# A change to a kernel

A Trainium2 kernel in Tile. Each change is traced through the code before it is run; then its result is given, and at the end why.

## The inputs

From the reference program:

~~~python
D_MODEL = 1024
BATCH = 1
SEQ = 1024
DEPTH = 1
D_MIX = D_MODEL
D_RWKV = D_MIX // 2
D_CONV = D_MIX - D_RWKV
HEAD_DIM = 64
N_RWKV_HEADS = D_RWKV // HEAD_DIM
N_CONV_GROUPS = D_CONV // HEAD_DIM
W_LORA = 32
A_LORA = 32
V_LORA = 32
G_LORA = 96
CONV_WIDTH = 31
FFN_CONV_WIDTH = 3
D_FF = 2816
GLU_COLS = 2 * D_CONV
RWKV_COLS = 3 * D_RWKV + W_LORA + A_LORA + G_LORA
COLS_FIRST = GLU_COLS + RWKV_COLS
COLS_REST = COLS_FIRST + V_LORA
RMS_EPS = 1e-6
LN_EPS = 1e-5
GN_EPS = 64e-5
kernel_name = "rwkv7_conformer_hymba_convffn_trunk"
_drawn_inputs = setup_inputs
def setup_inputs(seed: int = 0) -> dict:
    key = jax.random.key(seed)
    ks = iter(jax.random.split(key, 40))
    f32 = jnp.float32
    def nrm(shape, scale):
        return jax.random.normal(next(ks), shape, f32) * scale
    def unif(shape, lo, hi):
        return jax.random.uniform(next(ks), shape, f32, lo, hi)
    L, Lr = DEPTH, DEPTH - 1
    return {
        "x": nrm((BATCH, SEQ, D_MODEL), 1.0),
        "w_in_first": nrm((D_MODEL, COLS_FIRST), D_MODEL ** -0.5),
        "mu_first": unif((RWKV_COLS,), 0.0, 1.0),
        "w_in_rest": nrm((Lr, D_MODEL, COLS_REST), D_MODEL ** -0.5),
        "mu_rest": unif((Lr, RWKV_COLS + V_LORA), 0.0, 1.0),
        "vres_v0": nrm((Lr, D_RWKV), 0.5),
        "vres_up": nrm((Lr, V_LORA, D_RWKV), 0.1),
        "decay_w0": unif((L, D_RWKV), -6.0, 1.0),
        "decay_up": nrm((L, W_LORA, D_RWKV), 0.1),
        "iclr_a0": nrm((L, D_RWKV), 0.5),
        "iclr_up": nrm((L, A_LORA, D_RWKV), 0.1),
        "gate_up": nrm((L, G_LORA, D_RWKV), G_LORA ** -0.5),
        "k_k": 0.85 + nrm((L, D_RWKV), 0.05),
        "k_a": 1.0 + nrm((L, D_RWKV), 0.05),
        "r_k": nrm((L, N_RWKV_HEADS, HEAD_DIM), 0.1),
        "lnx_g": 1.0 + nrm((L, D_RWKV), 0.05),
        "lnx_b": nrm((L, D_RWKV), 0.01),
        "cconv_w": nrm((L, CONV_WIDTH, D_CONV), CONV_WIDTH ** -0.5),
        "cconv_b": nrm((L, D_CONV), 0.01),
        "cln_g": 1.0 + nrm((L, D_CONV), 0.05),
        "cln_b": nrm((L, D_CONV), 0.01),
        "w_out": nrm((L, D_MIX, D_MODEL), D_MIX ** -0.5),
        "norm_pre_mix": 1.0 + nrm((L, D_MODEL), 0.05),
        "norm_post_mix": 1.0 + nrm((L, D_MODEL), 0.05),
        "norm_pre_ffn": 1.0 + nrm((L, D_MODEL), 0.05),
        "norm_post_ffn": 1.0 + nrm((L, D_MODEL), 0.05),
        "ffn_up": nrm((L, D_MODEL, 2 * D_FF), D_MODEL ** -0.5),
        "ffn_conv_w": nrm((L, FFN_CONV_WIDTH, 2 * D_FF), FFN_CONV_WIDTH ** -0.5),
        "ffn_conv_b": nrm((L, 2 * D_FF), 0.01),
        "ffn_down": nrm((L, D_FF, D_MODEL), D_FF ** -0.5),
    }
def setup_inputs(seed=0):
    import zlib
    import numpy as np
    out = dict(_drawn_inputs(seed))
    spreads = {}
    factors = {'decay_up': 3.732, 'lnx_b': 8.0, 'cconv_b': 4.803, 'cln_b': 8.0, 'ffn_conv_b': 7.022}
    for name, (base, spread) in spreads.items():
        noise = np.random.default_rng([zlib.crc32(name.encode()), seed]).standard_normal(out[name].shape)
        drawn = base * np.exp(spread * noise) if base else spread * noise
        out[name] = __import__('jax').numpy.asarray(drawn.astype(out[name].dtype))
    for name, factor in factors.items():
        out[name] = (out[name] * factor).astype(out[name].dtype)
    return out
~~~

## The kernel

This version passes the check below. Parts that the changes do not touch are left out, as marked.

~~~python
import math
from contextlib import ExitStack, contextmanager
from itertools import cycle
from types import SimpleNamespace
import numpy as np
import concourse.bacc as bacc
import concourse.bass as bass
import concourse.mybir as mybir
import concourse.tile as tile
from concourse.bass_utils import run_bass_kernel_spmd
F32 = mybir.dt.float32
F32R = mybir.dt.float32r
BF16 = mybir.dt.bfloat16
AF = mybir.ActivationFunctionType
ALU = mybir.AluOpType
AX = mybir.AxisListType
PSUM = bass.MemoryType.PSUM
DRAM = bass.MemoryType.DRAM
P = 128
SEQ = 1024
D = 1024
KT = D // P
HALF = 512
QUARTER = 256
CH = 64
NCH = QUARTER // CH
NH = 8
D_RWKV = 512
D_CONV = 512
W_LORA = 32
A_LORA = 32
G_LORA = 96
CONV_W = 31
D_FF = 2816
FT = D_FF // P
HT = FT // 2
GLU = 2 * D_CONV
RMS_EPS = 1e-6
LN_EPS = 1e-5
GN_EPS = 64e-5
HELD = 5
DECAY = math.exp(-0.5)
BUFS = {"v": 2, "gd": 1, "pt": 6, "kk": 1, "l8": 5, "ca": 6, "ck": 6, "r": 2,
        "mixr": 1, "co": 4, "po": 1, "c": 4, "t2": 2}
EARLY, KEPT = 12, 8
JOINT = 10
PLAIN = FT - JOINT
PRIO = {"first": -1000, "top": 100000, "rwkv": 1000, "norm": 200000, "conv": 300000, "proj": 400000}
PARAMS = [
# ... lines 50 to 52 left out
    ("pre_mix", 8), ("pre_ffn", 8), ("cw", 4 * CONV_W),
    ("fw", 3 * 2 * FT), ("fb", 2 * FT),
]
POFF = {}
# ... lines 57 to 60 left out
NPAR = _o
CONSTS = [("ident", 128), ("blk", 128), ("mask", 65), ("scan", 256)]
COFF = {}
# ... lines 64 to 67 left out
NCONST = _o
def constants():
    c = np.zeros((P, NCONST), np.float32)
    def put(name, v):
        c[:, COFF[name][0]:COFF[name][1]] = v
    i = np.arange(P)
    put("ident", np.eye(P))
    put("blk", (i[:, None] // 64) == (i[None, :] // 64))
    put("mask", (i[:, None] % CH) <= np.arange(-1, CH)[None, :])
    put("scan", (np.arange(QUARTER) % CH != 0)[None, :])
    return c
class Trunk:
    def __init__(self, ctx, tc, a):
        self.ctx, self.tc, self.nc, self.a = ctx, tc, tc.nc, a
        self.at = dict(PRIO)
        self.n = 0
        self.low_pool = True
    def nm(self, s):
        self.n += 1
        return f"{s}_{self.n}"
    @contextmanager
    def stream(self, name):
        old, self.tc.cur_priority = self.tc.cur_priority, self.at[name]
        yield
        self.at[name], self.tc.cur_priority = self.tc.cur_priority, old
    def bank(self, tag="pb"):
        return self.psum.tile([P, 512], F32, tag=tag, bufs=self.banks[tag], name=self.nm(tag))
    def tl(self, tag, shape, dt=F32):
        return self.mix.tile(shape, dt, tag=tag, bufs=BUFS[tag], name=self.nm(tag))
    def par(self, name, j, n=P):
        c = POFF[name] + j
        return self.params[:n, c:c + 1]
    def con(self, name):
        return self.const[:, COFF[name][0]:COFF[name][1]]
    def mm(self, out, lhsT, rhs, start=True, stop=True, skip=False):
        return self.nc.tensor.matmul(out, lhsT, rhs, start=start, stop=stop, skip_group_check=skip)
    def after(self, i, first):
        self.tc.add_manual_dep(
            i.ins, first.ins.name,
            mybir.DependencyInfo(mybir.DependencyClass.NoSync, mybir.DependencyReason.DATA),
            reason="the bank's first matmul clears it")
    def chain(self, ins):
        for a, b in zip(ins, ins[1:]):
            self.after(b, a)
    def transpose(self, out, in_, n=P):
        self.nc.tensor.transpose(out, in_, self.con("ident")[:n, :n])
    def rstd(self, out, ssum, scale, eps, tag="var"):
        n = out.shape[1]
        v = self.small.tile([P, 8], F32, tag=tag, bufs=2, name=self.nm("var"))
        self.nc.vector.tensor_scalar(v[:, :n], ssum, scale, eps, ALU.mult, ALU.add)
        self.nc.gpsimd.tensor_tensor(out, v[:, :n], self.mhalf[:, :n], ALU.pow)
    def split(self, hi, lo, src, pool=False):
        eng = self.nc.gpsimd if pool else self.nc.vector
        return self.nc.scalar.copy(hi, src), eng.tensor_tensor(lo, src, hi.bitcast(F32), ALU.subtract)
    def weight(self, src, shape, home=None, held=None, kept=None):
        with self.tc.high_priority():
            raw = (self.f2p.tile(shape, F32, tag="f2", name=self.nm("wr")) if held is self.hp else
                   self.wp.tile(shape, F32, tag="wr", bufs=3, name=self.nm("wr")))
# ... lines 126 to 128 left out
            elif home:
                hi, lo = (home[0].tile(shape, F32R, tag=t, bufs=BUFS[t], name=self.nm("wm")) for t in home[1:])
            else:
                hi, lo = (self.wp.tile(shape, F32R, tag=t, bufs=2, name=self.nm(t)) for t in ("wh", "wl"))
# ... lines 133 to 140 left out
    def setup(self):
        nc, tc, ctx, a = self.nc, self.tc, self.ctx, self.a
        pool = lambda name, **kw: ctx.enter_context(tc.tile_pool(name=name, bufs=1, **kw))
        self.cp = pool("const")
        self.small = ctx.enter_context(tc.tile_pool(name="small", bufs=4))
        self.wp = ctx.enter_context(tc.tile_pool(name="wp", bufs=1))
        self.hp = ctx.enter_context(tc.tile_pool(name="hp", bufs=2 * KT))
# ... lines 148 to 151 left out
        self.params = cp.tile([P, NPAR], F32, name="params")
        self.const = cp.tile([P, NCONST], F32, name="const")
# ... lines 154 to 157 left out
        self.mhalf = cp.tile([P, 8], F32, name="mhalf")
        nc.gpsimd.memset(self.mhalf, -0.5)
        self.mixd = self.dp.tile([SEQ, D], F32, name="mixd")
        self.early = self.dp.tile([EARLY, P, HALF], F32, name="early")
        self.x1d = self.dp.tile([SEQ, D], F32, name="x1d")
        self.ssq = cp.tile([P, 8, 4], F32, name="ssq")
        self.lows = self.dp.tile([22, 2, P, 4, P], F32, name="lows")
        self.sums = self.dp.tile([4, HT, P, 512], F32, name="sums")
        self.plain = self.dp.tile([PLAIN, P, HALF], F32, name="plain")
        self.usums = self.dp.tile([4, P, 512], F32, name="usums")
        self.ecarry = cp.tile([P, 2, EARLY, 2], F32, name="ecarry")
    def setup_mixer(self, ctx):
        nc, tc, a = self.nc, self.tc, self.a
        pool = lambda name, bufs=1: ctx.enter_context(tc.tile_pool(name=name, bufs=bufs))
        cp = pool("mconst")
        self.mix = pool("mix")
        self.banks = {"pb": 2, "pc": 1, "pe": 2}
        self.xs = [self.psum.tile([P, 512], F32, name=f"xs{g}") for g in range(2)]
        self.wa = cp.tile([P, HALF], F32, name="wa")
        self.dw = cp.tile([P, 16 + 1024], F32, name="dw")
        nc.gpsimd.memset(self.dw[0:64, 528:1040], 0.0)
        self.Y = self.psum.tile([P, 512], F32, name="Y")
        self.lora = cp.tile([G_LORA, D_RWKV], F32, name="lora")
        nc.sync.dma_start(self.lora, a["lora"][:G_LORA, 2])
        self.lw = cp.tile([96, 2, D_RWKV], F32R, name="lw")
        for e in range(2):
            raw = self.wp.tile([P, D_RWKV], F32, tag="wr", bufs=3, name=self.nm("wr"))
            nc.sync.dma_start(raw, a["lora"][:, e])
            nc.scalar.copy(self.lw[:, e], raw[0:96])
            low = self.lw[64:96, e]
            nc.gpsimd.tensor_tensor(low, raw[64:96], low.bitcast(F32), ALU.subtract)
        self.lx = cp.tile([96, 2, QUARTER], F32R, name="lx")
        n = POFF["k_k"]
        self.omu = cp.tile([P, n], F32, name="omu")
        nc.vector.tensor_scalar(self.omu, self.params[:, :n], -1.0, 1.0, ALU.mult, ALU.add)
        self.hw0 = cp.tile([P, 8], F32, name="hw0")
        nc.vector.tensor_scalar(self.hw0, self.params[:, POFF["w0"]:POFF["w0"] + 8], 0.5, None, ALU.mult)
        self.ka = cp.tile([P, 8], F32, name="ka")
        ka = self.params[:, POFF["k_a"]:POFF["k_a"] + 4]
        nc.vector.tensor_scalar(self.ka[:, 0:4], ka, 0.5, None, ALU.mult)
        nc.vector.tensor_scalar(self.ka[:, 4:8], ka, -0.5, 1.0, ALU.mult, ALU.add)
        cw = self.params[:, POFF["cw"]:POFF["cw"] + 4 * CONV_W]
        nc.vector.tensor_scalar(cw, cw, 0.5, None, ALU.mult)
        self.carry = cp.tile([P, n], F32, name="carry")
        self.ccarry = cp.tile([P, 4, CONV_W - 1], F32, name="ccarry")
    def channels(self, rows, gname, hs, toks, tags=("pn",), diags=None):
        nc = self.nc
        n = len(rows) * P
# ... lines 206 to 222 left out
    def pair(self, what, pool):
        return tuple(pool.tile([P, HALF], F32R, tag="h", name=self.nm(what)) for _ in range(2))
    def pairs(self, what, pool=None):
        return [self.pair(what, pool or self.hp) for _ in range(KT)]
    def load_rows(self, h, rows):
        for t, row in enumerate(rows):
            rs = slice(h * HALF + t * P, h * HALF + (t + 1) * P)
            for j in range(2):
                self.nc.sync.dma_start(row[j], self.a["x"][rs, j * 512:(j + 1) * 512])
    def norm_rows(self, rows):
        nc = self.nc
        for t, row in enumerate(rows):
            ss = self.small.tile([P, 4], F32, tag="ss", name=self.nm("ss"))
            if t % 2:
                bs = self.small.tile([P, 4, 6], F32, tag="gn", bufs=3, name=self.nm("bs"))[:, 0:2]
# ... lines 238 to 248 left out
            nc.vector.tensor_scalar(row[1], row[1], ss[:, 3:4], None, ALU.mult)
    def project(self, src, m, hs, halves=False, kept=None):
        ps = self.bank()
        low = lambda j: kept and (kept[0], self.lows[kept[1], j, :, :, :m])
        if halves:
            ws = [self.weight(src[j], [P, 4, m], kept=low(j)) for j in range(2)]
            for ts in (slice(0, 256), slice(256, 512)):
                for k in range(KT):
                    (wh, wl), (hi, lo) = ws[k // 4], hs[k]
                    self.mm(ps[:m, ts], wh[:, k % 4], hi[:, ts], start=k == 0, stop=False)
                    self.mm(ps[:m, ts], wh[:, k % 4], lo[:, ts], start=False, stop=False)
                    self.mm(ps[:m, ts], wl[:, k % 4], hi[:, ts], start=False, stop=k == KT - 1)
            return ps
        for j in range(2):
            wh, wl = self.weight(src[j], [P, 4, m], kept=low(j))
            for kk in range(4):
                hi, lo = hs[4 * j + kk]
                first, last = j == 0 and kk == 0, j == 1 and kk == 3
                self.mm(ps[:m], wh[:, kk], hi, start=first, stop=False)
                self.mm(ps[:m], wh[:, kk], lo, start=False, stop=False)
                self.mm(ps[:m], wl[:, kk], hi, start=False, stop=last)
        return ps
    def shift(self, ps, out, mu, h, n=P):
        nc = self.nc
        m = self.params[:n, mu:mu + 1]
        with self.tc.high_priority():
            nc.scalar.activation(out, ps[:n], AF.Copy, scale=self.omu[:n, mu:mu + 1])
            if h == 1:
                nc.vector.scalar_tensor_tensor(
                    out[:, 0:1], self.carry[:n, mu:mu + 1], m, out[:, 0:1], ALU.mult, ALU.add)
            else:
                nc.vector.tensor_copy(self.carry[:n, mu:mu + 1], ps[:n, HALF - 1:HALF])
            nc.vector.scalar_tensor_tensor(
                out[:, 1:], ps[:n, :HALF - 1], m, out[:, 1:], ALU.mult, ALU.add)
    def wa_in(self, h, hs, st):
        nc = self.nc
        ps = self.project(self.a["w_wa"], 64, hs, kept=(h, 21))
        wa = self.wa[0:64]
        self.shift(ps, wa, POFF["mu_wa"], h, 64)
        nc.scalar.activation(wa[:W_LORA], wa[:W_LORA], AF.Tanh)
        st["wa"] = wa
    def gate_in(self, h, hs, st):
        nc = self.nc
        ps = self.project(self.a["w_g"], G_LORA, hs, kept=(h, 20))
        g = self.tl("gd", [G_LORA, HALF])
        self.shift(ps, g, POFF["mu_g"], h, G_LORA)
        nc.scalar.activation(g, g, AF.Tanh, scale=0.5)
        nc.vector.tensor_scalar(g, g, 0.5, 0.5, ALU.mult, ALU.add)
        st["g"] = g
    def rkv_in(self, h, hs, st, name):
        name, pp = name
        j = "rkv".index(name)
        if name == "v":
            t = self.tl("v", [P, 2, HALF])
        else:
            t = self.row("row", 4).rearrange("p (l t) -> p l t", l=2)
        for l in range(2):
            i = 4 * j + 2 * pp + l
            ps = self.project(self.a["w_in"][i], P, hs, h == 0 and name == "k" and pp == l == 0, (h, i))
            self.shift(ps, t[:, l], POFF["mu_r"] + i, h)
        st[name, pp] = t
# ... lines 310 to 329 left out
    def conv(self, st, i):
        nc = self.nc
        c, co, acc = st["c", i], self.tl("co", [P, HALF]), self.bank("pc")
        st["co", i] = co
        w = lambda j: self.par("cw", i * CONV_W + j)
        nc.scalar.activation(acc, c[:, :HALF], AF.Identity, scale=w(0), bias=self.par("cb", i))
        for j in range(1, CONV_W):
            out = co if j == CONV_W - 1 else acc
            nc.vector.scalar_tensor_tensor(out, c[:, j:j + HALF], w(j), acc, ALU.mult, ALU.add)
    def conv_norm(self, st):
        nc = self.nc
        co = [st["co", i] for i in range(4)]
        for t in range(4):
            sl = slice(t * P, (t + 1) * P)
            ps = self.bank("pc")
            for i in range(4):
                self.transpose(ps[:, i * P:(i + 1) * P], co[i][:, sl])
            bs = self.small.tile([P, 6], F32, tag="cs", name=self.nm("bs"))
            nc.vector.bn_stats(bs, ps)
            mv = self.small.tile([P, 4], F32, tag="cs", name=self.nm("mv"))
            nc.vector.bn_aggr(mv[:, 0:2], bs)
            self.rstd(mv[:, 2:3], mv[:, 1:2], 1.0, LN_EPS, "cv")
            xn = self.tl("t2", [P, D_CONV])
            nc.vector.tensor_scalar(xn, ps, mv[:, 0:1], mv[:, 2:3], ALU.subtract, ALU.mult)
            ps = self.bank("pc")
            for i in range(4):
                self.transpose(ps[:, i * P:(i + 1) * P], xn[:, i * P:(i + 1) * P])
            for i in range(4):
                st["normed"] = nc.scalar.activation(co[i][:, sl], ps[:, i * P:(i + 1) * P], AF.Silu,
                                     bias=self.par("cln_b", i), scale=self.par("cln_g", i))
    def elementwise(self, w):
# ... lines 361 to 367 left out
        w.GE = self.small.tile([P, NCH, NH], F32, tag="GE", bufs=2, name=self.nm("GE"))
# ... lines 369 to 385 left out
        for pp in range(2):
# ... lines 387 to 410 left out
            gd = self.small.tile([P, 2 * NCH], F32, tag="gd", bufs=4, name=self.nm("gd"))
# ... lines 412 to 430 left out
    def scores(self, w, j):
        nc = self.nc
        AR, BK = w.AR, w.BK
# ... lines 434 to 437 left out
        for c in (2 * j, 2 * j + 1):
            CA = self.tl("ca", [P, NH, CH])
# ... lines 440 to 449 left out
    def keys(self, w):
# ... lines 451 to 455 left out
        for c in range(NCH):
# ... lines 457 to 459 left out
            CK = self.tl("ck", [P, NH, CH])
# ... lines 461 to 468 left out
    def bonus(self, w):
        nc = self.nc
        for pp in range(2):
            bo = self.bank("pe")
            b = w.bon[pp]
            self.mm(bo, self.con("blk"), b.rearrange("p l t -> p (l t)"))
            nc.vector.tensor_tensor(b, bo.rearrange("p (l t) -> p l t", l=2),
                                    w.st["v", pp][:, :, w.off:w.off + QUARTER], ALU.mult)
    def inverses(self, w):
# ... lines 478 to 487 left out
        for j in range(1, 15):
            n = 15 - j
            tmp = self.small.tile([P, 56], F32, tag="sub", bufs=1, name=self.nm("sub"))
# ... lines 491 to 494 left out
    def merge(self, w):
# ... lines 496 to 508 left out
        ps = self.bank("pe")
        U = NCH * NH
# ... lines 511 to 536 left out
        def second(c, ps, tm, u):
            return self.mm(ps[0:32, u * 32:(u + 1) * 32], tm[:, u], RT[32:64, 8 * c + u, 32:64])
        def done(c, ps):
            us = slice(8 * c, 8 * c + 8)
            nc.scalar.copy(RT[0:32, us, 32:64], heads(ps[0:32, 0:256]))
            if c % 2:
                cs = slice(c - 1, c + 1)
                for hd in range(2):
                    w.merged = nc.scalar.copy(lv[64:128, hd, :, cs], w.AR[64 * hd:64 * hd + 64, :, cs, 0])
# ... lines 546 to 564 left out
    def values(self, w, c):
        R = w.R[c]
        for g in range(2):
            ps = self.xs[g][0:64, 256:512]
            for l in range(2):
                self.transpose(ps[:, l * P:(l + 1) * P],
                               w.st["v", g][:, l, w.off + c * CH:w.off + (c + 1) * CH])
            self.nc.scalar.copy(R[0:64, 4 * g:4 * g + 4], ps.rearrange("p (h t) -> p h t", h=4))
    def recurrence(self, w, c, mixr, last):
# ... lines 574 to 587 left out
        XG = []
        for g, gs in enumerate(groups):
            x = self.small.tile([P, 4, CH], F32, tag="XG", bufs=2, name=self.nm("XG"))
# ... lines 591 to 615 left out
    def finish(self, w, j, mixr):
# ... lines 617 to 621 left out
        s = self.small.tile([P, 3, 4, 2], F32, tag="gn", name=self.nm("gn"), bufs=3)
# ... lines 623 to 631 left out
        ps, gp = self.bank("pe"), self.bank("pe")
# ... lines 633 to 645 left out
    def w_out(self, h, mixr, co, behind=None):
        nc = self.nc
        if h == 0:
            acts = self.pairs("m")
        else:
            acts = []
            for _ in range(2):
                two = [self.tl("l8", [P, 4, HALF], F32R) for _ in range(2)]
                acts += [tuple(b[:, k] for b in two) for k in range(4)]
        with ExitStack() as gate:
            if behind is not None:
                gate.enter_context(self.tc.issue_after(behind.ins))
            for k in range(KT):
                self.split(*acts[k], mixr[:, k] if k < 4 else co[k - 4])
        def evac(ch, pss, post):
            for b, ps in enumerate(pss):
                o = self.tl("t2", [P, 512])
                with self.tc.high_priority():
                    nc.vector.tensor_tensor(
                        o.rearrange("p (t c) -> p t c", t=2), ps.rearrange("p (t c) -> p t c", t=2),
                        post.unsqueeze(1).broadcast_to([P, 2, 256]), ALU.mult)
                    for t in range(2):
                        tt = 4 * h + 2 * b + t
                        c = slice(t * 256, (t + 1) * 256)
                        nc.scalar.activation(ps[:, c], ps[:, c], AF.Square, accum_out=self.ssq[:, tt, ch:ch + 1])
                r = h * HALF + b * 256
                nc.sync.dma_start(
                    self.mixd[r:r + 256, ch * 256:(ch + 1) * 256].rearrange("(t p) c -> p t c", t=2),
                    o.rearrange("p (t c) -> p t c", t=2))
        for ch in range(4):
            post = self.tl("po", [P, 256])
            nc.sync.dma_start(post, self.a["post_mix"][:, ch * 256:(ch + 1) * 256].broadcast_to([P, 256]))
            pss = self.xs if ch == 1 else [self.bank("pe" if h and ch == 2 else "pb") for _ in range(2)]
            for k2 in range(KT // 2):
                wh, wl = self.weight(self.a["w_out"][ch, k2], [P, 2, 256], (self.mix, "ca", "ck") if h else None)
                for t in range(4):
                    for kk in range(2):
                        k = 2 * k2 + kk
                        hi, lo = acts[k]
                        s = slice(t * P, (t + 1) * P)
                        out = pss[t // 2][:, (t % 2) * 256:(t % 2 + 1) * 256]
                        start = k == 0 and t % 2 == 0
                        i = self.mm(out, hi[:, s], wh[:, kk], start=start, stop=False, skip=True)
                        if start:
                            first = i
                        elif k == 0 and kk == 0:
                            self.after(i, first)
                        self.mm(out, hi[:, s], wl[:, kk], start=False, stop=False, skip=True)
                        self.mm(out, lo[:, s], wh[:, kk], start=False, stop=k == KT - 1, skip=True)
            evac(ch, pss, post)
    def setup_ffn(self, ctx):
        nc, tc = self.nc, self.tc
        pool = lambda name, bufs=1: ctx.enter_context(tc.tile_pool(name=name, bufs=bufs))
        cp = pool("fconst")
        self.turn = cycle([lambda: self.xs[0], lambda: self.xs[1]]
                          + [lambda t=t: Trunk.bank(self, t) for t in ("pe", "pe", "pb", "pb")])
        self.bank = lambda tag="pb": self.Y if tag == "pn2" else Trunk.bank(self, "pc") if tag == "pn" else next(self.turn)()
        self.nrowp = pool("nrowp")
        self.ap = pool("actp", 2 * (FT - KT) - KEPT)
        self.h1p = pool("h1p", 2 * KT)
        self.tp = pool("tp", 8)
        self.f2p = pool("f2p", 6)
        self.post_ffn = cp.tile([P, D], F32, name="post_ffn")
        nc.sync.dma_start(self.post_ffn, self.a["post_ffn"].broadcast_to([P, D]))
        self.fcarry = cp.tile([P, 2, FT, 2], F32, name="fcarry")
        self.fss = cp.tile([P, 8, 2], F32, name="fss")
    def row(self, tag, n):
        return (self.rowp if tag == "row" else self.nrowp).tile([P, D], F32, tag=tag, bufs=n, name=self.nm(tag))
    def norm_ffn(self, h, row, piece, hs, ahead=2, tags=("pn",), dg=None, pool=None):
# ... lines 715 to 717 left out
        def channels(tp):
            if not tp:
                hs.extend(self.pairs("f", pool))
            ts = slice(2 * tp, 2 * tp + 2)
            self.channels(rows[ts], "pre_ffn", hs, slice(tp * 256, (tp + 1) * 256), tags, diags[ts] or None)
        r = self.small.tile([P, 8], F32, tag="nr", bufs=1, name=self.nm("nr"))
        sf = self.small.tile([P, 4, 4], F32, tag="sf", bufs=1, name=self.nm("sf"))
        nc.vector.tensor_reduce(r[:, 0:4], self.ssq[:, 4 * h:4 * h + 4], AX.X, ALU.add)
        self.rstd(r[:, 4:8], r[:, 0:4], 1.0 / D, RMS_EPS)
        for t in range(4):
# ... lines 728 to 743 left out
            else:
                nc.vector.tensor_scalar(dg[:, t], self.con("ident"), s[:, 3:4], None, ALU.mult)
                diags.append(dg[:, t])
            rows.append((x[:, :512], x[:, 512:]))
            yield
        channels(1)
    def taps(self, h, i, br, ps, acc):
        nc = self.nc
        ch = br * FT + i
        carry = (self.ecarry if i < EARLY else self.fcarry)[:, br, i]
        w = lambda j: self.par("fw", j * 2 * FT + ch)
        with self.tc.high_priority():
            nc.scalar.activation(acc, ps, AF.Identity, scale=w(2), bias=self.par("fb", ch))
            if h == 0:
                nc.scalar.copy(carry, ps[:, HALF - 2:])
            else:
                for c, k, j in ((0, 1, 1), (0, 0, 0), (1, 1, 0)):
                    a = acc[:, c:c + 1]
                    nc.scalar.activation(a, carry[:, k:k + 1], AF.Identity, scale=w(j), bias=a)
            for j in (1, 0):
                o = 2 - j
                nc.vector.scalar_tensor_tensor(acc[:, o:], ps[:, :HALF - o], w(j), acc[:, o:], ALU.mult, ALU.add)
    def ffn_pair(self, h, hs, i, temp, out=None):
        nc = self.nc
        accs = []
        for br in range(2):
            ps = self.project(self.a["ffn_up"][br * FT + i], P, hs)
            accs.append(temp())
            self.taps(h, i, br, ps, accs[br])
        nc.scalar.activation(accs[0], accs[0], AF.Gelu_apprx_tanh)
        out = accs[0] if out is None else out
        self.gated = nc.vector.tensor_tensor(out, accs[0], accs[1], ALU.mult)
        return out
    def beside(self, *parts):
        with ExitStack() as gate:
            for mark in (self.gated, self.low, self.load):
                gate.enter_context(self.tc.issue_after(mark.ins))
            for p in parts:
                next(p, None)
    def four(self, ps, w, hs, start, stop):
        wh, wl = w
        for k, (hi, lo) in enumerate(hs):
            self.mm(ps, wh[:, k], hi, start=start and k == 0, stop=False, skip=True)
            self.mm(ps, wh[:, k], lo, start=False, stop=False, skip=True)
            self.mm(ps, wl[:, k], hi, start=False, stop=stop and k == 3, skip=True)
    def gates(self, hs, acts, firsts, side):
        nc = self.nc
        old = []
        def second(i, ps, act):
            self.four(ps, self.weight(self.a["ffn_up"][i, 1], [P, 4, P]), hs[4:], False, True)
            self.taps(0, i, 0, ps, act)
            self.gated = nc.scalar.activation(act, act, AF.Gelu_apprx_tanh)
        for n, i in enumerate(range(PLAIN, FT)):
            ps = self.bank()
            self.four(ps, self.weight(self.a["ffn_up"][i, 0], [P, 4, P]), hs[:4], True, True)
            with self.tc.high_priority():
                nc.vector.tensor_copy(firsts[n], ps)
            old.append((i, ps, acts[n]))
            if n >= 3:
                second(*old.pop(0))
# ... lines 804 to 807 left out
    def act_sums(self, h0, h1, S):
        nc = self.nc
        f = lambda t: t.bitcast(F32)
        add = lambda o, x, y: nc.vector.tensor_tensor(o, x, y, ALU.add)
        sub = lambda o, x, y: nc.vector.tensor_tensor(o, x, y, ALU.subtract)
        def pair(n, hi, lo, src):
            self.split(hi, lo, src)
            S[n].append((hi, lo))
        for k in range(4):
            a11, a12, a21, a22 = h0[k], h0[4 + k], h1[k], h1[4 + k]
            two = [p.tile([P, D], F32R, tag=t, bufs=4, name=self.nm("s")) for p, t in ((self.nrowp, "nrow"), (self.rowp, "row"))]
            x, y, z = (self.f2p.tile([P, HALF], F32, tag="f2", name=self.nm("r")) for _ in range(3))
            whole = lambda out, a: add(out, f(a[0]), f(a[1]))
            whole(z, a11)
            whole(x, a21)
            sub(z, z, x)
            pair(3, *a11, z)
            whole(y, a22)
            add(x, x, y)
            pair(1, two[0][:, :512], two[0][:, 512:], x)
            yield
            sub(y, y, z)
            pair(2, two[1][:, :512], two[1][:, 512:], y)
            whole(z, a12)
            sub(z, z, y)
            pair(4, *a12, z)
            yield
    def shared(self, i, S, A22, act0, act1, raws):
        nc = self.nc
        temp = lambda: self.f2p.tile([P, HALF], F32, tag="f2", name=self.nm("acc"))
        kview = lambda t: t.rearrange("p (k m) -> p k m", k=4)
        up = self.a["ffn_up"]
        def add(out, x, y):
            with self.tc.high_priority():
                nc.vector.tensor_tensor(out, x, y, ALU.add)
        if raws is None:
            T = lambda n: self.weight(kview(self.usums[n - 1]), [P, 4, P])
            b22 = lambda: self.weight(up[FT + i, 1], [P, 4, P])
        else:
            with self.tc.high_priority():
                b11, b12, b21, b22r = raws
                for n in (1, 3, 0, 2):
                    self.load = nc.sync.dma_start(kview(raws[n]), up[n % 2 * FT + i, n // 2])
                t3 = self.wp.tile([P, HALF], F32, tag="wr", bufs=3, name=self.nm("t3"))
                self.four_sums(b11, b12, b21, b22r, t3)
            def pair(raw):
                with self.tc.high_priority():
                    hi, lo = (self.wp.tile([P, HALF], F32R, tag=t, bufs=2, name=self.nm(t)) for t in ("wh", "wl"))
                    self.low = self.split(hi, lo, raw, True)[1]
                return kview(hi), kview(lo)
            T = lambda n: pair((b12, b11, t3, b21)[n - 1])
            b22 = lambda: pair(b22r)
        x, y, z = (self.bank() for _ in range(3))
        self.four(x, T(2), S[2], True, True)
        add(act1, act1, x)
        self.four(y, T(1), S[1], True, True)
        W = temp()
        add(W, act1, y)
        self.four(z, T(3), S[3], True, True)
        add(x, W, z)
        self.four(y, b22(), S[4], False, True)
        add(y, act1, y)
        self.four(z, T(4), A22, False, True)
        add(z, act1, z)
        two = [temp() for _ in range(2)]
        self.taps(0, i, 1, y, two[0])
        nc.vector.tensor_tensor(act0, act0, two[0], ALU.mult)
        self.taps(1, i, 0, z, act1)
        nc.scalar.activation(act1, act1, AF.Gelu_apprx_tanh)
        self.taps(1, i, 1, x, two[1])
        nc.vector.tensor_tensor(act1, act1, two[1], ALU.mult)
    def four_sums(self, b11, b12, b21, b22, t3):
        sub = lambda o, x, y, op=ALU.subtract: self.nc.gpsimd.tensor_tensor(o, x, y, op)
        sub(t3, b22, b12)
        sub(b12, b12, b11)
        sub(b11, t3, b11, ALU.add)
        sub(b21, b21, b11)
    def weight_sums(self):
        nc, a = self.nc, self.a
        work = [(lambda r, c, j=j: a["ffn_down"][c, r * HT + j], lambda n, j=j: self.sums[n - 1, j]) for j in range(HT)]
        work.insert(2, (lambda r, c: a["ffn_up"][c * FT + PLAIN, r].rearrange("p k m -> p (k m)"),
                        lambda n: self.usums[n - 1]))
        for src, dst in work:
            b = [self.tp.tile([P, 512], F32, tag="tp", name=self.nm("b")) for _ in range(4)]
            for n in range(4):
                nc.sync.dma_start(b[n], src(n // 2, n % 2))
            self.four_sums(*b, b[3])
            for n, t in ((3, 3), (1, 1), (2, 0), (4, 2)):
                nc.sync.dma_start(dst(n), b[t])
            yield
    def ffn_out(self, tt, f):
        nc = self.nc
        rs = slice(tt * P, (tt + 1) * P)
        cut = lambda c: slice(c * 512, (c + 1) * 512)
        xs = [self.f2p.tile([P, 512], F32, tag="f2", name=self.nm("x")) for _ in range(2)]
        for c, x in enumerate(xs):
            nc.sync.dma_start(x, self.x1d[rs, cut(c)])
        s = self.small.tile([P, 2], F32, tag="ss", name=self.nm("ss"))
# ... lines 906 to 910 left out
    def ffn_down(self, acts):
# ... lines 912 to 915 left out
        B = lambda r, c: lambda j: self.a["ffn_down"][c, r * HT + j]
        T = lambda n: lambda j: self.sums[n - 1, j]
        X = [self.bank() for _ in range(4)]
        Y = [self.bank(t) for t in ("pb", "pb", "pn", "pn2")]
        halves = lambda: [row[:, c * 512:(c + 1) * 512] for row in (self.row("nrow", 4) for _ in range(2)) for c in range(2)]
        four = lambda: [self.tp.tile([P, 512], F32, tag="tp", name=self.nm("c")) for _ in range(4)]
        def tt(out, a, b, op=ALU.add):
            nc.vector.tensor_tensor(out, a, b, op)
            return out
        def s3(j):
            return tt(self.f2p.tile([P, HALF], F32, tag="f2", name=self.nm("s3")), A11[j], A21[j], ALU.subtract)
        def product(banks, src, wt, start, after, then=lambda j: None, held=(), soon=True):
            ops, n = [], HT - len(held)
            for j in range(HT):
# ... lines 930 to 947 left out
        def mms(ps, t, op, start, stop):
            return [self.mm(ps, a[:, t * P:(t + 1) * P], w, start=start and i == 0, stop=stop and i == 2, skip=True)
                    for i, (a, w) in enumerate(op)]
        def norm(h, t, c, f, src, junk):
            nc.scalar.activation(junk, src, AF.Square, accum_out=self.fss[:, 4 * h + t, c:c + 1])
            tt(f, src, self.post_ffn[:, c * 512:(c + 1) * 512], ALU.mult)
# ... lines 954 to 957 left out
        product(X, lambda j: A12[j], B(1, 0), False, lambda t: norm(
            0, t, 0, c11[t], X[t], self.f2p.tile([P, 512], F32, tag="f2", name=self.nm("junk"))))
        c21 = four()
        late = []
        def hold(j, every=2):
            if j % every == 1 and len(late) < HELD:
                late.append(self.weight(B(1, 1)(HT - HELD + len(late)), [P, 512], held=self.hp))
        def after4(j):
            tt(A22[j], A21[j], A22[j])
        def after5(j):
            hold(j, 3)
            tt(A11[j], A22[j], A11[j], ALU.subtract)
        def after6(j):
            hold(j)
            tt(A12[j], A12[j], A11[j], ALU.subtract)
        product(Y, lambda j: A22[j], T(4), False, lambda t: tt(c21[t], s1[t], Y[t]), after4)
        product(X, lambda j: A22[j], T(1), True, lambda t: tt(s7[t], s7[t], X[t]), after5)
        def second(t):
            tt(c21[t], c21[t], Y[t])
            tt(s1[t], s1[t], Y[t])
            norm(1, t, 0, c21[t], c21[t], Y[t])
            tt(s7[t], s7[t], s1[t])
            norm(1, t, 1, s7[t], s7[t], Y[t])
            self.ffn_out(4 + t, (c21[t], s7[t]))
        def last(t):
            tt(s1[t], s1[t], X[t])
            norm(0, t, 1, s1[t], s1[t], X[t])
            self.ffn_out(t, (c11[t], s1[t]))
        product(Y, lambda j: A11[j], T(2), True, second, after6, soon=False)
        product(X, lambda j: A12[j], B(1, 1), False, last, held=late)
    def run(self):
        nc = self.nc
        self.setup()
        sts = [{}, {}]
        with ExitStack() as ctx:
            self.setup_mixer(ctx)
            h0, early = self.mixer(sts)
        with ExitStack() as ctx:
            self.setup_ffn(ctx)
            h1 = []
            norm = self.norm_ffn(1, lambda: self.row("nrow", 4),
                                 lambda: self.f2p.tile([P, HALF], F32, tag="f2", name=self.nm("m")), h1, 3,
                                 ("pn", "pn2"), pool=self.h1p)
            sums = self.weight_sums()
            temp = lambda: self.f2p.tile([P, HALF], F32, tag="f2", name=self.nm("acc"))
            act = lambda: self.ap.tile([P, HALF], F32, tag="act", name=self.nm("act"))
            for i, e in enumerate(early[:KEPT]):
                nc.sync.dma_start(self.early[i], e)
            one = [self.ffn_pair(0, h0, i, temp, act()) for i in range(EARLY, PLAIN)]
            both = [[act() for _ in range(JOINT)] for _ in range(2)]
            turn = cycle((True, False))
            self.gates(h0, *both, lambda: self.beside(*[norm] if len(h1) == 0 else [norm, sums] if next(turn) else []))
            list(norm)
            S = [[] for _ in range(5)]
            ss = self.act_sums(h0, h1, S)
            for i in range(PLAIN):
                nc.sync.dma_start(self.plain[i], self.ffn_pair(1, h1, i, temp))
                self.beside(sums, ss)
            list(ss)
            list(sums)
            raws = [self.h1p.tile([P, HALF], F32, tag="h", name=self.nm("b")) for _ in range(8)]
            for n, i in enumerate(range(PLAIN, FT)):
                self.shared(i, S, h1[4:], both[0][n], both[1][n], raws[n % 2 * 4:n % 2 * 4 + 4] if n else None)
            kept = []
            for i in range(0, KEPT, 2):
                two = self.row("row", 4)
                nc.sync.dma_start(two.rearrange("p (i t) -> p i t", i=2), self.early[i:i + 2].rearrange("i p t -> p i t"))
                kept += [two[:, :HALF], two[:, HALF:]]
            back = [self.hp.tile([P, HALF], F32, tag="h", name=self.nm("act")) for _ in range(2 * KT)]
            for i in range(KEPT, EARLY):
                nc.sync.dma_start(back[PLAIN + i - KEPT], self.early[i])
            for i in range(PLAIN):
                nc.sync.dma_start(back[i], self.plain[i])
            acts = [kept + back[PLAIN:] + one + both[0], back[:PLAIN] + both[1]]
            self.ffn_down(acts)
    def mixer(self, sts):
        nc, tc = self.nc, self.tc
        W = [None] * 4
        mixes = [None] * 2
        def project(h, hs, names):
            with self.stream("proj"):
                for n in names.split():
                    if n == "w":
                        self.wa_in(h, hs, sts[h])
                    elif n == "g":
                        self.gate_in(h, hs, sts[h])
                    elif n[0] == "u":
                        self.glu_in(h, hs, sts[h], int(n[1]))
                    else:
                        self.rkv_in(h, hs, sts[h], (n[0], int(n[1])))
        def weave(*parts):
            with self.stream("rwkv"):
                parts = list(parts)
                while parts:
                    parts = [p for p in parts if next(p, parts) is None]
        def quarter(q):
            W[q] = SimpleNamespace(off=(q % 2) * QUARTER, st=sts[q // 2], GD=[], bon=[], R=[], CA=[], CK=[])
            return self.elementwise(W[q])
        def chunk(q, c):
            with self.stream("rwkv"):
                if c == 0:
                    W[q].R.append(self.R)
                self.values(W[q], c)
                self.recurrence(W[q], c, mixes[q // 2], q == 3 and c == NCH - 1)
        def step(fn, q, *args):
            if q < 4:
                with self.stream("rwkv"):
                    fn(W[q], *args)
        def prepare(q):
            c = lambda i: chunk(q - 1, i) if q else None
            f = lambda i: step(self.finish, q - 1, i, mixes[(q - 1) // 2]) if q else None
            c(0)
            if q == 2:
                c(1)
                f(0)
            step(self.scores, q, 0)
            step(self.scores, q, 1)
            if q == 2:
                c(2)
                c(3)
                f(1)
                c = f = lambda i: None
            c(1)
            step(self.keys, q)
            step(self.inverses, q)
            if q != 2:
                step(self.bonus, q)
            c(2)
            if q % 2:
                weave(self.merge(W[q]))
            c(3)
            f(0)
            f(1)
            if q in (0, 2):
                weave(self.merge(W[q]), quarter(q + 1))
        def conv(h, i, behind=None):
            with ExitStack() as gate, self.stream("conv"):
                if behind is not None:
                    gate.enter_context(tc.issue_after(behind.ins))
                self.conv(sts[h], i)
        def conv_norm(h):
            with self.stream("conv"):
                self.conv_norm(sts[h])
        def channels(rows, hs):
            with self.stream("norm"):
                self.channels(rows, "pre_mix", hs, slice(0, HALF), ("pe", "pb", "pb"))
# ... lines 1104 to 1131 left out
        hs = self.pairs("h")
        channels(rows, hs)
        mixes[0] = self.tl("mixr", [P, 4, HALF])
        prepare(1)
        project(1, hs, "k0 k1 w r0 r1")
        weave(quarter(2))
        conv(0, 2, W[1].mark)
        conv(0, 3, W[1].mark)
        conv_norm(0)
        project(1, hs, "u0 u1 u2 u3")
        prepare(2)
        project(1, hs, "v0 v1 g")
        step(self.bonus, 2)
        conv(1, 0, sts[0]["normed"])
        conv(1, 1, sts[0]["normed"])
        with self.stream("proj"):
            self.w_out(0, mixes[0], [sts[0]["co", i] for i in range(4)])
        mixes[1] = self.tl("mixr", [P, 4, HALF])
        prepare(3)
        with self.stream("top"):
            h0 = []
            dg = self.tl("kk", [P, 4, QUARTER]).rearrange("p a (b t) -> p (a b) t", b=2)
            list(self.norm_ffn(0, lambda: self.row("row", 4), lambda: self.tl("pt", [P, HALF]), h0, 2,
                               ("pb",), dg))
        conv(1, 2, W[3].mark)
        conv(1, 3)
        conv_norm(1)
        early = []
        with self.stream("proj"):
            piece = lambda: self.tl("pt", [P, HALF])
            for i in range(EARLY):
                if i >= KEPT:
                    early.append(self.early[i])
                    nc.sync.dma_start(early[-1], self.ffn_pair(0, h0, i, piece))
                    continue
                if i % 2 == 0:
                    two = self.row("row", 4)
                early.append(self.ffn_pair(0, h0, i, piece, two[:, i % 2 * HALF:(i % 2 + 1) * HALF]))
        prepare(4)
        with self.stream("proj"):
            self.w_out(1, mixes[1], [sts[1]["co", i] for i in range(4)], W[3].merged)
        return h0, early
def pack(ins):
    f = lambda n: np.asarray(ins[n], np.float32)
    out = {}
    out["x"] = f("x").reshape(SEQ, D)
    w = f("w_in_first")
    def kmajor(cols):
        m = cols.shape[1]
        return np.ascontiguousarray(cols.reshape(2, 4, P, m).transpose(0, 2, 1, 3))
    q0 = GLU
    starts = [q0 + i * P for i in range(12)] + [i * P for i in range(8)]
    out["w_in"] = np.stack([kmajor(w[:, s:s + P]) for s in starts])
    o3 = q0 + 3 * D_RWKV
    out["w_wa"] = kmajor(w[:, o3:o3 + W_LORA + A_LORA])
    out["w_g"] = kmajor(w[:, o3 + W_LORA + A_LORA:])
    lora = np.zeros((P, 3, D_RWKV), np.float32)
    for i in range(3):
        lora[32 * i:32 * i + 32, 0] = f("decay_up")[0]
        lora[32 * i:32 * i + 32, 1] = f("iclr_up")[0]
    lora[:G_LORA, 2] = f("gate_up")[0]
    out["lora"] = lora
    def rows(m, nk):
        return np.ascontiguousarray(m.reshape(nk, P, 2, 512).transpose(2, 0, 1, 3))
    out["w_out"] = np.ascontiguousarray(
        f("w_out")[0].reshape(KT // 2, 2, P, 4, 256).transpose(3, 0, 2, 1, 4))
    out["ffn_down"] = rows(f("ffn_down")[0], FT)
    up = f("ffn_up")[0]
    out["ffn_up"] = np.ascontiguousarray(up.reshape(2, 4, P, 2 * FT, P).transpose(3, 0, 2, 1, 4))
    mu = f("mu_first")
    def pad(v):
        r = np.zeros(P, np.float32)
        r[:v.size] = v
        return r
    o = 3 * D_RWKV
    vals = {
        "mu_r": mu[:512], "mu_k": mu[512:1024], "mu_v": mu[1024:1536],
        "mu_wa": pad(mu[o:o + 64]), "mu_g": pad(mu[o + 64:]),
        "k_k": f("k_k")[0], "k_a": f("k_a")[0], "r_k": f("r_k")[0].reshape(-1),
        "lnx_g": f("lnx_g")[0], "lnx_b": f("lnx_b")[0], "w0": f("decay_w0")[0], "a0": f("iclr_a0")[0],
        "cb": f("cconv_b")[0], "cln_g": f("cln_g")[0], "cln_b": f("cln_b")[0],
        "pre_mix": f("norm_pre_mix")[0], "pre_ffn": f("norm_pre_ffn")[0],
        "cw": f("cconv_w")[0].reshape(CONV_W, 4, P).transpose(1, 0, 2).reshape(-1),
        "fw": f("ffn_conv_w")[0].reshape(-1), "fb": f("ffn_conv_b")[0],
    }
    out["params"] = np.ascontiguousarray(
        np.concatenate([vals[n].reshape(c, P) for n, c in PARAMS]).T)
    out["consts"] = constants()
    out["post_mix"] = f("norm_post_mix")
    out["post_ffn"] = f("norm_post_ffn")
    return out
def build(nc, arrays):
    a = {n: nc.dram_tensor(n, v.shape, F32, kind="ExternalInput").ap() for n, v in arrays.items()}
    a["out"] = nc.dram_tensor("out", (SEQ, D), F32, kind="ExternalOutput").ap()
    with tile.TileContext(nc, schedule_with_timeline_sim=True) as tc, ExitStack() as ctx:
        Trunk(ctx, tc, a).run()
def kernel(**inputs):
    arrays = pack(inputs)
    nc = bacc.Bacc("TRN2", target_bir_lowering=False, num_devices=1)
    build(nc, arrays)
    res = run_bass_kernel_spmd(nc, [arrays], core_ids=[0])
    return np.asarray(res.results[0]["out"]).reshape(np.shape(inputs["x"]))
~~~

## The check

Each version is built for the chip and then run in the instruction-level simulator with its race detector on. The run must end, and the outputs must be finite and agree with the reference within bounds. A version can fail by a data race, a semaphore race, a deadlock, NaN or inf, wrong values, a read of memory that it has not written, or a refusal by the build. The simulator fills memory that was never written with NaN and refuses most reads of bytes that still belong to an earlier tile. Tile gives a tile its slot at its first write; tiles of one tag take their slots in the order in which the code first writes them, while other ready work may be reordered; a deadlock over slots is found when the kernel is built. The race detector takes semaphore waits and drains, with what follows from them, as order. Queue order serves between TensorE's matmuls and transposes, except in the row-tile case below; on another engine it does not order a compute instruction's write after an earlier compute instruction's read, whatever the distance. It also counts as data races, when nothing orders them, two engines on one PSUM bank and 32-partition quadrant, reads included; two matmuls from different row tiles of one tiling mode into one bank and quadrant; and two Pool instructions in which different Q7 cores both read or both write the same 16 partitions, the cores being counted from each operand's start partition. A wait on an engine's compute instruction covers its earlier compute instructions. Most reads of SBUF or PSUM bytes last written under another tensor's name are refused, padding included.

## Change 1, to the kernel above

~~~diff
--- before.py
+++ after.py
@@ -42,7 +42,7 @@
 DECAY = math.exp(-0.5)
 BUFS = {"v": 2, "gd": 1, "pt": 6, "kk": 1, "l8": 5, "ca": 6, "ck": 6, "r": 2,
         "mixr": 1, "co": 4, "po": 1, "c": 4, "t2": 2}
-EARLY, KEPT = 12, 8
+EARLY, KEPT = 10, 8
 JOINT = 10
 PLAIN = FT - JOINT
 PRIO = {"first": -1000, "top": 100000, "rwkv": 1000, "norm": 200000, "conv": 300000, "proj": 400000}
~~~

### Trace

1. The only hunk changes `EARLY, KEPT = 12, 8` to `EARLY, KEPT = 10, 8`. Printed uses of EARLY:
   - the shape of `self.early`, now [10, P, HALF]
   - the shape of `self.ecarry`, now [P, 2, 10, 2]
   - the loop `for i in range(EARLY)` in `mixer`
   - the choice of carry in `taps`
   - `one = [... for i in range(EARLY, PLAIN)]`
   - the reload loop `range(KEPT, EARLY)`

   Tags touched are "act", "h" in `hp`, "pt" and "row". PLAIN stays 22 - 10 = 12.

2. Does any index run past the smaller buffers? In `mixer`, i runs 0..9. For i = 0..7 the result goes into halves of "row" tiles, which is unchanged. For i = 8, 9 it is stored to `self.early[8]` and `self.early[9]`, both inside 10 rows. The stores `for i, e in enumerate(early[:KEPT])` reach rows 0..7. All are in bounds.

3. Are the conv carries consistent? `taps` uses `(self.ecarry if i < EARLY else self.fcarry)`. Pairs 10 and 11 of half 0 now run after `setup_ffn`, where `self.fcarry` has been created with FT columns. Half 0 writes fcarry columns 10 and 11, and the PLAIN loop of half 1 reads the same columns. For i = 0..9 both halves use ecarry. The carries close.

4. Now `one`. Before, range(12, 12) was empty. Now it is i = 10, 11, so `self.ffn_pair(0, h0, i, temp, act())` makes two "act" tiles, written by `self.gated = nc.vector.tensor_tensor(out, ...)`. Their operands are f2 temporaries in SBUF, legal for VectorE.

5. How many "act" slots are there? `self.ap = pool("actp", 2 * (FT - KT) - KEPT)` gives 2 * (22 - 8) - 8 = 20. The `act` lambda passes no bufs of its own. `both` takes 2 * JOINT = 20 tiles. Before, that made 20 tiles on 20 slots with no reuse. Now 2 + 20 = 22 tiles are wanted.

6. In what order are they first written?
   - `one[0]` and `one[1]` take slots 1 and 2.
   - In `gates`, n = 0, 1, 2 copy into `firsts[0..2]`.
   - n = 3 copies `firsts[3]`, then `second(*old.pop(0))` writes `acts[0]` through `taps`.
   - n = 9 writes `firsts[9]` and `acts[6]`, making 2 + 10 + 7 = 19 tiles.
   - Three entries remain in `old`; lines after that loop are left out, but `both[0][7..9]` are read by `shared` and so must be written.

   `acts[7]` is the 20th tile. `acts[8]` and `acts[9]` are the 21st and 22nd and need slots given back.

7. Can any of the first 20 be released in time? `one` goes into `acts = [kept + back[PLAIN:] + one + both[0], ...]`, at positions 12 and 13 of half 0, and that list goes to `ffn_down`. `both[1][n]` is read and written by `shared` and again handed to `ffn_down`; the same holds for `both[0][0..7]`. So no early release comes from `gates` or the PLAIN loop.

8. Could `ffn_down` get ahead and free `one`? `second(8, ...)` must read its PSUM bank in `taps` before that bank is reusable. Banks come from `next(self.turn)()` over `xs[0]`, `xs[1]`, two "pe" and two "pb". The PLAIN loop, `shared` and `ffn_down` go round the same six banks, so their later matmuls wait for that read. `ffn_down` opens with `X = [self.bank() for _ in range(4)]` and `Y` over "pb", so it lies behind too. The `taps` activation waits for a slot, the slot waits for reads in `ffn_down`, and those wait for the banks behind `taps`. The cycle closes.

9. A second fault is in the list itself. `back[PLAIN + i - KEPT]` is loaded for i = 8, 9, hence `back[12]` and `back[13]`. `back[PLAIN:]` still has four tiles, so `back[14]` and `back[15]` enter `acts[0]` with no printed writer. The list is 8 + 4 + 2 + 10 = 24 long instead of 22, shifting features against weights. How `ffn_down` slices it is left out. This would give an unwritten read or wrong values, but only in a kernel that got past scheduling.

10. Ranking: 22 live "act" tiles on 20 slots holds on every schedule and is met while slots are assigned at build. The unwritten `back` tiles come behind it. The forecast is a deadlock over the "act" slots.

Verdict before the run: it deadlocks (chance of passing: 2 in 100).

### Result

The version deadlocked.

~~~text
DeadlockException: Deadlock detected!
Tile act_1780_11319 (needed by I-11323, InstDMACopy from kernel.py::1028) is waiting for a slot of tag 'h' of pool 'hp' (bufs=16); all of that tag's slots are held by f_868_5973, f_869_5974, f_870_5975, f_871_5976, f_872_5977, f_873_5978, f_874_5979, f_875_5980, f_876_5981, f_877_5982, f_878_5983, f_879_5984, f_880_5985, f_881_5986, f_882_5987, f_883_5988.
Tile b_1597_10115 (needed by I-10238, InstDMACopy from kernel.py::850) is waiting for a slot of tag 'h' of pool 'h1p' (bufs=16); all of that tag's slots are held by f_1288_8454, f_1289_8455, f_1290_8456, f_1291_8457, f_1292_8458, f_1293_8459, f_1294_8460, f_1295_8461, f_1296_8462, f_1297_8463, f_1298_8464, f_1299_8465, f_1300_8466, f_1301_8467, f_1302_8468, f_1303_8469.
Tile act_1223_8158 (needed by I-8754, InstActivation from kernel.py::756) is waiting for a slot of tag 'act' of pool 'actp' (bufs=20); all of that tag's slots are held by act_1183_7978, act_1198_8063, act_1215_8150, act_1216_8151, act_1217_8152, act_1218_8153, act_1219_8154, act_1220_8155, act_1221_8156, act_1222_8157, act_1225_8160, act_1226_8161, act_1227_8162, act_1228_8163, act_1229_8164, act_1230_8165, act_1231_8166, act_1232_8167, act_1233_8168, act_1234_8169.
Tile wh_1405_9078 (needed by I-9080, InstTensorCopy from kernel.py::121) is waiting for a slot of tag 'wh' of pool 'wp' (bufs=2); all of that tag's slots are held by wh_1398_9035, wh_1401_9053.
Tile wr_1424_9171 (needed by I-9172, InstDMACopy from kernel.py::126) is waiting for a slot of tag 'wr' of pool 'wp' (bufs=3); all of that tag's slots are held by wr_1404_9076, wr_1407_9094, wr_1421_9153.
If the tiles on a line above must be live at the same time, raise bufs= for their tag or give some of them another tag.
  line 1231, in kernel: build(nc, arrays)
  line 1226, in build: with tile.TileContext(nc, schedule_with_timeline_sim=True) as tc, ExitStack() as ctx:
~~~

## Trying a fix

Steps 5 to 8 found this: act_1223 is `both[0][8]`; the 20 "act" slots hold act_1183 and act_1198 (`one`), eight of `both[0]` and ten of `both[1]`. The repair can place pairs 10 and 11 elsewhere; step 9's unfilled `back[14]` and `back[15]` suit them, without more SBUF.

~~~diff
--- before.py
+++ after.py
@@ -159,5 +159,5 @@
         nc.gpsimd.memset(self.mhalf, -0.5)
         self.mixd = self.dp.tile([SEQ, D], F32, name="mixd")
-        self.early = self.dp.tile([EARLY, P, HALF], F32, name="early")
+        self.early = self.dp.tile([PLAIN, P, HALF], F32, name="early")
         self.x1d = self.dp.tile([SEQ, D], F32, name="x1d")
         self.ssq = cp.tile([P, 8, 4], F32, name="ssq")
@@ -1004,5 +1004,6 @@
             for i, e in enumerate(early[:KEPT]):
                 nc.sync.dma_start(self.early[i], e)
-            one = [self.ffn_pair(0, h0, i, temp, act()) for i in range(EARLY, PLAIN)]
+            for i in range(EARLY, PLAIN):
+                nc.sync.dma_start(self.early[i], self.ffn_pair(0, h0, i, temp))
             both = [[act() for _ in range(JOINT)] for _ in range(2)]
             turn = cycle((True, False))
@@ -1025,9 +1026,9 @@
                 kept += [two[:, :HALF], two[:, HALF:]]
             back = [self.hp.tile([P, HALF], F32, tag="h", name=self.nm("act")) for _ in range(2 * KT)]
-            for i in range(KEPT, EARLY):
+            for i in range(KEPT, PLAIN):
                 nc.sync.dma_start(back[PLAIN + i - KEPT], self.early[i])
             for i in range(PLAIN):
                 nc.sync.dma_start(back[i], self.plain[i])
-            acts = [kept + back[PLAIN:] + one + both[0], back[:PLAIN] + both[1]]
+            acts = [kept + back[PLAIN:] + both[0], back[:PLAIN] + both[1]]
             self.ffn_down(acts)
     def mixer(self, sts):
~~~

Only the 20 tiles of `both` now use "act". Pairs 10 and 11 go through "f2" temporaries to rows 10 and 11 of `self.early`, then into `back[14]` and `back[15]`; the first list is 8 + 4 + 10 = 22 long. No SBUF pool grows. Four extra draws rotate the six banks, which stay distinct in `ffn_down`. The remaining risk is the changed schedule or an ordering that rests on left-out lines. Chance of passing: 85 in 100.

The patched version passed the check.

The run confirms that 20 "act" slots suffice once pairs 10 and 11 leave that pool; the patched version was not run on a chip. The patch cures the fault for the check and keeps `EARLY` at 10. It gives up keeping those two pairs in SBUF: each goes to `self.early` and back. No run tested the `back` hunks alone. `2 * (FT - KT) - KEPT` still equals `2 * JOINT` only by its present numbers.

## Why change 1 failed

A tile takes its slot at its first write, and a cycle over slots stops the build; the stated check gives this rule. Before the change the empty `one` protected the pool, whose size does not depend on `EARLY`.

The `hp` and `h1p` lines of the message likely follow from the blocked pair: the tiles of `h0` and `h1` still hold their slots, so the loads into `back` and `raws` wait. `shared` reads the `h0` tiles through `S[3]` and `S[4]`, and half of `h1` as `A22`; the `PLAIN` loop and `act_sums` read all of `h1`. The weight tiles likely queue behind the blocked pair too.

On a chip. The build stops while the instructions are being ordered, so no program exists and nothing reaches a chip.

The trace in hindsight. The forecast before the first run was right. Steps 5 to 7 decided it, and the message confirms the count. Step 1 lists "row", whose use step 2 rightly finds unchanged, and leaves out "f2", on which the two pairs of `one` now draw.

Step 8 has two wrong details. "`second(8, ...)`" should be i = 20, since the loop starts at `PLAIN` = 12. "`Y` over "pb"" covers two of four: "pn" gives the "pc" bank and "pn2" gives `self.Y`, outside the six of `turn`. The cycle does not need them.

Steps 6, 8 and 9 touch left-out lines of `gates` and `ffn_down`. The message settles the slot doubt. Step 9's second fault never ran by itself. The patched version loads `back[14]` and `back[15]` and drops `one` from the list, so the length is 22 again.

To carry over. When a constant that splits a loop range between stages is changed, recount every list built from the ranges against the fixed slots of its pool, above all a list that was empty before and whose tiles stay live to the last stage.
